# A change to a kernel

A Trainium2 kernel in Tile. Each change is traced through the code before it is run; then its result is given, and at the end why.

## The inputs

From the reference program:

~~~python
D_MODEL = 1024
BATCH = 1
SEQ = 1024
DEPTH = 1
N_MEM = 256
RET_HEADS = 4
RET_DV = D_MODEL // 2 // RET_HEADS
RET_DK = RET_DV // 2
RET_QK_W = RET_HEADS * RET_DK
RET_V_W = RET_HEADS * RET_DV
DIFF_HEADS = 4
DIFF_DH = D_MODEL // 2 // DIFF_HEADS // 2
DIFF_DV = 2 * DIFF_DH
DIFF_QK_W = DIFF_HEADS * 2 * DIFF_DH
DIFF_V_W = DIFF_HEADS * DIFF_DV
MIX_W = RET_V_W + DIFF_V_W
IN_COLS = 2 * RET_QK_W + 2 * RET_V_W + 2 * DIFF_QK_W + DIFF_V_W
XATTN_HEADS = 4
XATTN_DH = D_MODEL // XATTN_HEADS
D_FF = ((8 * D_MODEL // 3 + 127) // 128) * 128
RET_CHUNK = 128
Q_BLOCK = 128
ROPE_BASE = 10000.0
EPS = 1e-6
CHUNK = 64
N_MIXERS = 2
N_POOL_LAYERS = (DEPTH + N_MIXERS - 1) // N_MIXERS
N_GLA_LAYERS = DEPTH // N_MIXERS
POOL_WIDTH = D_MODEL
POOL_WINDOWS = (2, 4, 8, 16)
POOL_GROUPS = len(POOL_WINDOWS)
POOL_GROUP_DIM = POOL_WIDTH // POOL_GROUPS
GLA_HEADS = 4
GLA_KEY_WIDTH = D_MODEL // 2
GLA_VALUE_WIDTH = D_MODEL
GLA_HEAD_K = GLA_KEY_WIDTH // GLA_HEADS
def setup_inputs(seed=0):
    out = dict(first_inputs(seed))
    for name, value in second_inputs(seed + 1).items():
        if name != "x":
            out[name + "_2"] = value
    return out
def setup_inputs(seed=0):
    import zlib
    import numpy as np
    out = dict(_drawn_inputs(seed))
    spreads = {}
    factors = {'ffn1_norm': 4.518,
     'ret_out_norm': 7.858,
     'diff_lq1': 7.277,
     'diff_lk1': 8.0,
     'diff_out_norm': 5.625,
     'xattn_norm': 8.0,
     'mem_norm': 8.0,
     'ffn2_norm': 7.998,
     'norm_w_2': 4.281,
     'pool_group_b_2': 5.313,
     'final_norm_w_2': 7.99,
     'diff_lq2': 8.0,
     'diff_lk2': 8.0}
    for name, (base, spread) in spreads.items():
        noise = np.random.default_rng([zlib.crc32(name.encode()), seed]).standard_normal(out[name].shape)
        drawn = base * np.exp(spread * noise) if base else spread * noise
        out[name] = __import__('jax').numpy.asarray(drawn.astype(out[name].dtype))
    for name, factor in factors.items():
        out[name] = (out[name] * factor).astype(out[name].dtype)
    return out
~~~

## The kernel

This version passes the check below.

~~~python
import math
from contextlib import ExitStack
import numpy as np
import concourse.bass as bass
import concourse.tile as tile
from concourse import mybir
from concourse._compat import with_exitstack
F32 = mybir.dt.float32
F32R = mybir.dt.float32r
I32 = mybir.dt.int32
AF = mybir.ActivationFunctionType
ALU = mybir.AluOpType
AX = mybir.AxisListType.X
P = 128
D = 1024
S = 1024
NK = D // P
MEM0 = 5
X0 = 0
NPRE = 3
XA = 5
H2 = 512
NF = 22
NM = 256
EPS = 1e-6
GAINS = ["ffn1_norm", "mix_norm", "xattn_norm", "mem_norm", "ffn2_norm", "final_norm",
         "norm_w_2", "pool_group_b_2", "pool_scale_2", "final_norm_w_2"]
@with_exitstack
def block_kernel(ctx: ExitStack, tc: tile.TileContext, a: dict, out: bass.AP):
    nc = tc.nc
    V, A, T, G = nc.vector, nc.scalar, nc.tensor, nc.gpsimd
    const = ctx.enter_context(tc.tile_pool(name="const", bufs=1))
    sb = ctx.enter_context(tc.tile_pool(name="sb", bufs=1))
    ps = ctx.enter_context(tc.tile_pool(name="ps", bufs=1, space=bass.MemoryType.PSUM))
    dr = ctx.enter_context(tc.tile_pool(name="dr", bufs=1, space=bass.MemoryType.DRAM))
    cnt = [0]
    def nm(s):
        cnt[0] += 1
        return f"{s}_{cnt[0]}"
    TAGS = {"raw": 2, "A": 4, "B": 4, "g": 5, "acc": 4}
    ROLES = {"raw": "raw", "acc": "acc",
             "m": "A", "u2": "g",
             "g": "g", "hA": "A", "hB": "B",
             "p": "A", "aT": "B", "v": "B", "tab": "B", "tp": "g", "qs": "g", "oh": "acc",
             "xo": "A", "xp": "A", "xq": "B", "kv": "g",
             "pl": "A", "y": "B", "u": "g"}
    def pt(role, shape, dt=F32):
        tag = ROLES.get(role, role)
        return sb.tile([P] + shape, dt, tag=tag, bufs=TAGS[tag], name=nm(role))
    def b4(shape, dt=F32R):
        return sb.tile([P] + shape, dt, tag="b4", bufs=24, name=nm("b4"))
    def nt(shape=[H2], dt=F32):
        return sb.tile([P] + shape, dt, tag="nt", bufs=3, name=nm("nt"))
    def ty(n, dt=F32):
        tag, bufs = ("ty", 24) if n <= 4 else ("tz", 6)
        return sb.tile([P, n], dt, tag=tag, bufs=bufs, name=nm(tag))
    def acc_tile():
        return sb.tile([P, H2], F32, tag="acc", bufs=TAGS["acc"], name=nm("acc"))
    def rs_tile(n=H2):
        return sb.tile([P, n], F32, tag="rs", bufs=2, name=nm("rs"))
    def w4():
        return sb.tile([P, 1024], F32R, tag="w", bufs=10, name=nm("w"))
    def sc2():
        return ps.tile([P, 2, H2], F32, tag="sc", bufs=2, name=nm("sc"))
    def mm1():
        return ps.tile([P, H2], F32, tag="mm", bufs=2, name=nm("mm"))
    def ax1():
        return ps.tile([P, H2], F32, tag="ax", bufs=2, name=nm("ax"))
    def dram(shape, dt=F32):
        n = nm("dr")
        return dr.tile(shape, dt, tag=n, name=n)
    def dma(dst, src):
        dst, src = (t.bitcast(F32) if t.dtype == F32R else t for t in (dst, src))
        nc.sync.dma_start(dst, src)
    def cload(name, shape, pool=const):
        t = pool.tile(shape, F32, tag=name, name=name + "_sb")
        dma(t, a[name])
        return t
    def split(hi, lo, src):
        A.activation(hi, src, AF.Copy)
        V.tensor_tensor(lo, src, hi.bitcast(F32), op=ALU.subtract)
    def load_raw(src, role="raw"):
        r = pt(role, [1024])
        dma(r, src)
        return r
    def load_w(src, r=None):
        if r is None:
            r = load_raw(src)
        hi, lo = w4(), w4()
        split(hi, lo, r)
        return hi, lo
    def wcol(w, c):
        return w[0][:, tsl(c)], w[1][:, tsl(c)]
    PASS = ((0, 0), (0, 1), (1, 0))
    def mm3(o, pairs):
        n = len(pairs)
        for i, (w, x) in enumerate(pairs):
            for j, (p, q) in enumerate(PASS):
                T.matmul(o, w[p], x[q], start=(i == 0 and j == 0), stop=(i == n - 1 and j == 2))
    def rsqrt(v, n):
        i, y, t = ty(n, I32), ty(n), ty(n)
        V.tensor_scalar(i, v.bitcast(I32), 1, None, op0=ALU.arith_shift_right)
        V.tensor_scalar(y.bitcast(I32), i, -1.0, 1597463007.0, op0=ALU.mult, op1=ALU.add)
        for _ in range(3):
            V.scalar_tensor_tensor(t, v, -0.5, y, op0=ALU.mult, op1=ALU.mult)
            V.tensor_tensor(t, t, y, op=ALU.mult)
            V.scalar_tensor_tensor(y, t, 1.5, y, op0=ALU.add, op1=ALU.mult)
        return y
    def sums(acc, n):
        o = ax1()
        for j, t in enumerate(acc):
            for i in range(n):
                T.matmul(o[:, j * n + i:j * n + i + 1], t[:, tsl(i)], inv, start=True, stop=True)
        return o
    def rows(y, n, both=False):
        o = ax1()[:, :n * P]
        for t in range(n):
            tc.keep_in_program_order(T.matmul(o[:, tsl(t)], y[:, t:t + 1].to_broadcast([P, P]), ident, start=True, stop=True))
        r = rs_tile(n * P)
        A.activation(r, o, AF.Copy)
        return (r, o) if both else r
    def weave(a, na, b, nb):
        ia = ib = 0
        while ia < na or ib < nb:
            if ib >= nb or (ia < na and ia * nb <= ib * na):
                next(a, None)
                ia += 1
            else:
                next(b, None)
                ib += 1
        for g in (a, b):
            for _ in g:
                pass
    def sl(h):
        return slice(h * H2, (h + 1) * H2)
    def tsl(t):
        return slice(t * P, (t + 1) * P)
    gains = cload("gains", [P, 80])
    ones = const.tile([P, P], F32, tag="ones", name="ones")
    V.memset(ones, 1.0)
    inv = const.tile([P, 1], F32, tag="inv", name="inv")
    V.memset(inv, 1.0 / D)
    def gcol(name, d):
        c = GAINS.index(name) * 8 + d
        return gains[:, c:c + 1]
    class Norm:
        def __init__(self, gain, first=None):
            self.gain, self.first = gain, first
            self.t = [[None] * NK, [None] * NK]
            self.acc = [[None, None], [None, None]]
            self._rs = [None, None]
            self.rs1 = [None, None]
            self._nat = [None, None]
        def add(self, h, d, x, sq_pool=False):
            t = self.t[h][d] = b4([2, H2])
            g = self.gain(d)
            A.activation(t[:, 0, :], x, AF.Copy, scale=g)
            V.scalar_tensor_tensor(t[:, 1, :], x, g, t[:, 0, :].bitcast(F32), op0=ALU.mult, op1=ALU.subtract)
            q = nt() if d else acc_tile()
            if sq_pool:
                G.tensor_tensor(q, x, x, op=ALU.mult)
            else:
                A.activation(q, x, AF.Square)
            if d == 0:
                self.acc[h][0] = q
            if self.first:
                f = self.first(d)
                if d == 0:
                    acc = self.acc[h][1] = acc_tile()
                    V.tensor_scalar(acc, q, f, None, op0=ALU.mult)
                else:
                    acc = self.acc[h][1]
                    V.scalar_tensor_tensor(acc, q, f, acc, op0=ALU.mult, op1=ALU.add)
            if d:
                G.tensor_tensor(self.acc[h][0], self.acc[h][0], q, op=ALU.add)
        def nat_rs(self, h):
            if self._nat[h] is None:
                o = sums([t for t in self.acc[h] if t is not None], 4)
                n = 8 if self.first else 4
                v = ty(n)
                V.tensor_scalar(v[:, 0:4], o[:, 0:4], EPS, None, op0=ALU.add)
                if self.first:
                    V.scalar_tensor_tensor(v[:, 4:8], v[:, 0:4], EPS, o[:, 4:8], op0=ALU.mult, op1=ALU.add)
                y = rsqrt(v, n)
                z = sb.tile([P, n], F32, tag="rsn", bufs=3, name=nm("rsn"))
                V.tensor_copy(z, y)
                self.rs1[h] = z[:, 0:4]
                self._nat[h] = z[:, n - 4:n]
            return self._nat[h]
        def rs(self, h):
            if self._rs[h] is None:
                self._rs[h] = rows(self.nat_rs(h), 4)
            return self._rs[h]
        def nat(self, tt):
            return self.nat_rs(tt // 4)[:, tt % 4:tt % 4 + 1]
        def x(self, k, h, c=slice(0, H2)):
            t = self.t[h][k]
            return t[:, 0, c], t[:, 1, c]
    def nat_group(src, gi, xs, ntt, evac):
        w = [load_w(src[gi, q]) for q in range(4)]
        for tt in range(ntt):
            o = mm1()
            n = 0
            for k in range(NK):
                x = xs(k, tt)
                for p, q in ((0, 0), (1, 0), (0, 1)):
                    T.matmul(o, x[q], w[k // 2][p][:, (k % 2) * H2:(k % 2 + 1) * H2], start=(n == 0), stop=(n == 23))
                    n += 1
            evac(tt, o)
            yield
    def run(g):
        for _ in g:
            pass
    xT = [[None] * 4 for _ in range(2)]
    def xt(h, d):
        return xT[h][d // 2][:, d % 2, :]
    kT_d = dram([NK, 2, P, NM])
    v_d = dram([2, 2, P, D])
    memT = [b4([4, NM], F32) for _ in range(2)]
    wk_raw, wk0 = {}, (w4(), w4())
    r = pt("raw", [1024])
    for i in range(4):
        if i < 2:
            dma(r[:, sl(i)], a["wk"][0][:, sl(i)])
            split(wk0[0][:, sl(i)], wk0[1][:, sl(i)], r[:, sl(i)])
        dma(memT[i // 2][:, i % 2 * 2:i % 2 * 2 + 2], a["memT"][2 * i:2 * i + 2].rearrange("k p t -> p k t"))
    ident = cload("ident", [P, P])
    for t in range(1, 1 + NPRE):
        wk_raw[t] = load_raw(a["wk"][t], "raw" if t < 2 else "aT")
    mhi, mlo = [pt("m", [4, NM], F32R) for _ in range(2)], [pt("m", [4, NM], F32R) for _ in range(2)]
    for k in range(NK):
        x = memT[k // 4][:, k % 4, :]
        g = gcol("mem_norm", k)
        hi, lo = mhi[k // 4][:, k % 4, :], mlo[k // 4][:, k % 4, :]
        A.activation(hi, x, AF.Copy, scale=g)
        V.scalar_tensor_tensor(lo, x, g, hi.bitcast(F32), op0=ALU.mult, op1=ALU.subtract)
    def xm(k, c):
        return mhi[k // 4][:, k % 4, c], mlo[k // 4][:, k % 4, c]
    def mem_gen():
        macc = acc_tile()[:, :NM]
        for k in range(NK):
            x = memT[k // 4][:, k % 4, :]
            q = nt([NM]) if k else macc
            G.tensor_tensor(q, x, x, op=ALU.mult)
            if k:
                G.tensor_tensor(macc, macc, q, op=ALU.add)
        def evac(t, o):
            f = pt("u2", [2, NM])
            V.tensor_tensor(f, o.rearrange("p (t m) -> p t m", t=2), mrs.unsqueeze(1).to_broadcast([P, 2, NM]), op=ALU.mult)
            hi, lo = pt("u2", [2, NM], F32R), pt("u2", [2, NM], F32R)
            split(hi, lo, f)
            dma(kT_d[t:t + 2, 0].rearrange("t p m -> p t m"), hi)
            dma(kT_d[t:t + 2, 1].rearrange("t p m -> p t m"), lo)
        prev = None
        for t in range(0, NK, 2):
            o = mm1()
            for i in range(2):
                w = load_w(a["wk"][t + i], wk_raw.get(t + i)) if t + i else wk0
                mm3(o[:, i * NM:(i + 1) * NM], [(wcol(w, k), xm(k, slice(0, NM))) for k in range(NK)])
                if i == 0:
                    if t == 2:
                        o1 = sums([macc], 2)
                        mv = ty(2)
                        V.tensor_scalar(mv, o1[:, 0:2], EPS, None, op0=ALU.add)
                        mrn = rsqrt(mv, 2)
                    yield
            if t == 2:
                mrs = rows(mrn, 2)
                evac(*prev)
            if t:
                evac(t, o)
            prev = t, o
            yield
        for g in range(4):
            w = [load_w(a["wv"][g, q]) for q in range(2)]
            hi, lo = pt("u2", [2, NM], F32R), pt("u2", [2, NM], F32R)
            for tt in range(2):
                o = mm1()[:, :NM]
                n = 0
                for k in range(NK):
                    x = xm(k, tsl(tt))
                    for p, q in ((0, 0), (1, 0), (0, 1)):
                        T.matmul(o, x[q], w[k // 4][p][:, (k % 4) * NM:(k % 4 + 1) * NM], start=(n == 0), stop=(n == 23))
                        n += 1
                r = mrn[:, tt:tt + 1]
                A.activation(hi[:, tt, :], o, AF.Copy, scale=r)
                V.scalar_tensor_tensor(lo[:, tt, :], o, r, hi[:, tt, :].bitcast(F32), op0=ALU.mult, op1=ALU.subtract)
            for hl, t in ((0, hi), (1, lo)):
                dma(v_d[:, hl, :, g * NM:(g + 1) * NM].rearrange("t p e -> p t e"), t)
            yield
    mem = mem_gen()
    def ffn(nrm, wg, wu, wd, finish, between=()):
        def gu(fs, hmajor, role):
            w = {}
            hid = {f: [] for f in fs}
            for f, h in [(f, h) for h in range(2) for f in fs] if hmajor else [(f, h) for f in fs for h in range(2)]:
                if f not in w:
                    w[f] = load_w(wg[f]), load_w(wu[f])
                o = sc2()
                nrm.nat_rs(h)
                for j in range(2):
                    mm3(o[:, j, :], [(wcol(w[f][j], k), nrm.x(k, h)) for k in range(NK)])
                g, u = pt("g", [H2]), pt("g", [H2])
                r = nrm.rs(h)
                V.tensor_tensor(g, o[:, 0, :], r, op=ALU.mult)
                A.activation(g, g, AF.Silu)
                V.tensor_tensor(u, o[:, 1, :], r, op=ALU.mult)
                V.tensor_tensor(u, u, g, op=ALU.mult)
                t = pt(role, [2, H2], F32R)
                split(t[:, 0, :], t[:, 1, :], u)
                hid[f].append((t[:, 0, :], t[:, 1, :]))
                if hmajor:
                    for fn in between[len(hid[fs[0]]) + len(hid[fs[1]]) - 1:][:1]:
                        fn()
            return [(load_w(wd[f]), hid[f]) for f in fs]
        def down(blk, last):
            for h in range(2):
                for d in range(NK):
                    o = mm1() if d % 2 else ax1()
                    mm3(o, [(wcol(w, d), hid[h]) for w, hid in blk])
                    V.scalar_tensor_tensor(xt(h, d), o, 0.5, xt(h, d), op0=ALU.mult, op1=ALU.add)
                    if last:
                        finish(h, d)
        prev = None
        for b in range(NF // 2):
            now = gu([2 * b, 2 * b + 1], b == 0, "hA" if b % 2 else "hB")
            if prev is not None:
                down(prev, False)
            prev = now
        down(prev, True)
    def finisher(nrm, spill=None):
        def finish(h, d):
            nrm.add(h, d, xt(h, d))
            if spill is not None:
                dma(spill[d][:, sl(h)], xt(h, d))
        return finish
    def load_xT(h, src, js=range(4)):
        for j in js:
            xT[h][j] = b4([2, H2], F32)
            for e in range(2):
                dma(xT[h][j][:, e, :], src[2 * j + e][:, sl(h)])
    n1 = Norm(lambda d: gcol("ffn1_norm", d))
    def x_in(h, js=range(4)):
        load_xT(h, a["xT"], js)
        for j in js:
            for d in (2 * j, 2 * j + 1):
                n1.add(h, d, xt(h, d), d % 2 == 0)
    def mem_next(n):
        for _ in range(n):
            next(mem, None)
    for i in range(MEM0):
        next(mem)
        if 0 <= i - X0 < 4:
            x_in(0, [i - X0])
    nmix = Norm(lambda d: gcol("mix_norm", d))
    xs1 = [dram([P, S]) for _ in range(NK)]
    ffn(n1, a["w1g"], a["w1u"], a["w1d"], finisher(nmix, xs1),
        (lambda: mem_next(3), lambda: (x_in(1), mem_next(1)), lambda: mem_next(1), lambda: mem_next(9)))
    nxa = Norm(lambda d: gcol("xattn_norm", d))
    cmask = cload("cmask", [P, P])
    dgain = const.tile([P, 4], F32, tag="dgain", name="dgain_sb")
    dma(dgain, a["dgain"])
    V.tensor_scalar(dgain, dgain, 0.8, None, op0=ALU.mult)
    lv = pt("qs", [4, 64])
    for i in range(4):
        dma(lv[:, i, :], a["dlam"][i].partition_broadcast(P))
    lam = const.tile([P, 4], F32, tag="lam", name="lam_sb")
    le = ty(2)
    for i in range(2):
        lp = pt("qs", [64])
        V.tensor_tensor(lp, lv[:, 2 * i, :], lv[:, 2 * i + 1, :], op=ALU.mult)
        V.tensor_reduce(le[:, i:i + 1], lp, axis=AX, op=ALU.add)
    le2 = ty(2)
    A.activation(le2, le, AF.Exp)
    V.tensor_tensor(lam[:, 0:1], le2[:, 1:2], le2[:, 0:1], op=ALU.subtract)
    V.tensor_scalar(lam[:, 1:2], lam[:, 0:1], -0.2, None, op0=ALU.add)
    neglam = lam[:, 1:2]
    def xmix(k, tt):
        return nmix.x(k, tt // 4, tsl(tt % 4))
    dv_d = dram([8, P, H2])
    def evac_dv(tt, o):
        f = pt("tp", [H2])
        A.activation(f, o, AF.Copy, scale=nmix.nat(tt))
        dma(dv_d[tt], f)
    yd_d = [dram([2, P, S]) for _ in range(4)]
    dqk_d = [[dram([2, P, S]) for _ in range(2)] for _ in range(4)]
    def diff_proj(hd):
        w = [load_w(a["win_t"][j * 4 + hd]) for j in range(2)]
        for h in range(2):
            for j in range(2):
                o = mm1()
                nmix.nat_rs(h)
                mm3(o, [(wcol(w[j], k), nmix.x(k, h)) for k in range(NK)])
                f = pt("tp", [H2])
                V.scalar_tensor_tensor(f, o, 0.125 if j == 0 else 1.0, nmix.rs(h), op0=ALU.mult, op1=ALU.mult)
                hi, lo = pt("tp", [H2], F32R), pt("tp", [H2], F32R)
                split(hi, lo, f)
                dma(dqk_d[hd][j][0, :, sl(h)], hi)
                dma(dqk_d[hd][j][1, :, sl(h)], lo)
                yield
    def diff_attn(hd):
        qd, kd = dqk_d[hd]
        def load(h):
            q, k1, k2 = b4([2, H2]), b4([2, H2]), b4([2, H2])
            for t, src in ((k1, (kd, 0, kd, 0)), (q, (qd, 0, qd, 1)), (k2, (kd, 1, kd, 1))):
                for i in range(2):
                    dma(t[i * 64:i * 64 + 64], src[2 * i][src[2 * i + 1], :, sl(h)].rearrange("(c p) t -> p c t", c=2))
            return q, k1, k2
        qk = [load(0), load(1)]
        v = pt("v", [8, P])
        dma(v, dv_d[:, :, tsl(hd)].rearrange("t p e -> p t e"))
        oh, ss = [None] * 2, [None] * 2
        def weights(half, il):
            w = (half * 4 + il + 1) * P
            r = ty(2)
            pr, sm = [], []
            for c in range(2):
                o = sc2().rearrange("p b n -> p (b n)")
                for b in range(half + 1):
                    n = max(min(w - b * H2, H2), 256)
                    for ki in (1, 2):
                        T.matmul(o[:, b * H2:b * H2 + n], qk[half][0][:, c, tsl(il)], qk[b][ki][:, c, :n],
                                 start=(ki == 1), stop=(ki == 2))
                V.tensor_tensor(o[:, w - P:w], o[:, w - P:w], cmask, op=ALU.add)
                m, s = ty(1), ty(1)
                V.tensor_reduce(m, o[:, :w], axis=AX, op=ALU.max, negate=True)
                p = pt("p", [S])
                A.activation(p[:, :w], o[:, :w], AF.Exp, bias=m, accum_out=s)
                V.reciprocal(r[:, c:c + 1], s)
                pr.append(p)
                sm.append(s)
            r1 = ty(1)
            V.tensor_scalar(r1, r[:, 1:2], sm[0], neglam, op0=ALU.mult, op1=ALU.mult)
            V.scalar_tensor_tensor(pr[0][:, :w], pr[1][:, :w], r1, pr[0][:, :w], op0=ALU.mult, op1=ALU.add)
            return pr[0], r
        def turn(half, il, p, r):
            i = half * 4 + il
            aT = pt("aT", [S])
            for j0 in range(0, i + 1, 4):
                nj = min(4, i + 1 - j0)
                o = ax1()
                for j in range(nj):
                    T.transpose(o[:, tsl(j)], p[:, tsl(j0 + j)], ident)
                A.activation(aT[:, j0 * P:(j0 + nj) * P], o[:, :nj * P], AF.Copy)
            return aT, r
        def values(half, il, aT, r):
            i = half * 4 + il
            if il == 0:
                oh[half], ss[half] = pt("oh", [4, P]), ty(4)
            oo = ax1()
            for j in range(i + 1):
                T.matmul(oo[:, :P], aT[:, tsl(j)], v[:, j, :], start=(j == 0), stop=(j == i))
            A.activation(oh[half][:, il, :], oo[:, :P], AF.Copy, scale=r[:, 0:1])
            q = pt("qs", [P])
            A.activation(q, oh[half][:, il, :], AF.Square, accum_out=ss[half][:, il:il + 1])
        def close(half, il):
            if il < 3:
                return
            vv = ty(4)
            V.tensor_scalar(vv, ss[half], 1.0 / P, EPS, op0=ALU.mult, op1=ALU.add)
            y = rsqrt(vv, 4)
            for il in range(4):
                t = oh[half][:, il, :]
                V.tensor_scalar(t, t, y[:, il:il + 1], None, op0=ALU.mult)
        def store(half, il):
            if il < 3:
                return
            o = ax1()
            for il in range(4):
                T.transpose(o[:, tsl(il)], oh[half][:, il, :], ident)
            hi, lo = nt([H2], F32R), nt([H2], F32R)
            A.activation(hi, o, AF.Copy, scale=dgain[:, hd:hd + 1])
            V.scalar_tensor_tensor(lo, o, dgain[:, hd:hd + 1], hi.bitcast(F32), op0=ALU.mult, op1=ALU.subtract)
            dma(yd_d[hd][0, :, sl(half)], hi)
            dma(yd_d[hd][1, :, sl(half)], lo)
        return weights, turn, values, close, store
    qk_d, rv_d = dram([8, P, H2]), dram([8, P, H2])
    def evac_qk(tt, o):
        t = pt("tp", [8, 2, 32])
        A.activation(t.rearrange("p h c d -> p (h c d)"), o, AF.Copy, scale=nmix.nat(tt))
        tab = pt("tab", [2, 8, 2, 32])
        dma(tab, a["rot"][tt])
        u = pt("tp", [8, 2, 32])
        for c in range(2):
            V.tensor_tensor(u[:, :, c, :], t[:, :, 1 - c, :], tab[:, 1, :, c, :], op=ALU.mult)
        V.tensor_tensor(t, t, tab[:, 0], op=ALU.mult)
        V.tensor_tensor(u, u, t, op=ALU.add)
        dma(qk_d[tt], u.rearrange("p h c d -> p (h c d)"))
    def evac_rv(tt, o):
        f = pt("tp", [H2])
        A.activation(f, o, AF.Copy, scale=nmix.nat(tt))
        dma(rv_d[tt], f)
    run(diff_proj(0))
    run(nat_group(a["win_n"], 3, xmix, 8, evac_dv))
    def attn_gen():
        units = [(hd, u) for hd in range(4) for u in range(8)]
        heads, x = {}, {}
        for n in range(len(units) + 4):
            for stage in range(5):
                m = n - stage
                if not 0 <= m < len(units):
                    continue
                hd, u = units[m]
                if hd not in heads:
                    heads[hd] = diff_attn(hd)
                half, il = u // 4, u % 4
                fn = heads[hd][stage]
                if stage == 0:
                    x[m] = fn(half, il)
                elif stage < 3:
                    x[m] = fn(half, il, *x[m])
                else:
                    fn(half, il)
            yield
    def proj_gen():
        yield from diff_proj(1)
        yield from diff_proj(2)
        yield from diff_proj(3)
        yield from nat_group(a["win_n"], 0, xmix, 8, evac_qk)
        yield from nat_group(a["win_n"], 1, xmix, 8, evac_rv)
    weave(attn_gen(), 36, proj_gen(), 28)
    rc = b4([2, H2], F32)
    rmask, rgain = rc[:, 0, :], rc[:, 1, :]
    dma(rgain, a["rgain"].partition_broadcast(P))
    dma(rmask, a["rmask"])
    gch = const.tile([P, 2], F32, tag="gch", name="gch_sb")
    dma(gch, a["gch"])
    qd2 = b4([2, 2, 2, P], F32)
    G.memset(qd2, 0.0)
    yr = [None, None]
    gts = [None] * 4
    def evac_rg(tt, o):
        if tt % 2 == 0:
            gts[tt // 2] = pt(("aT", "v", "tab", "aT")[tt // 2], [2, H2])
        f = gts[tt // 2][:, tt % 2, :]
        A.activation(f, o, AF.Silu, scale=nmix.nat(tt))
        V.tensor_tensor(f, f, rgain, op=ALU.mult)
    def ret_gen():
        qkv, kz, inn, os_ = [None] * 8, [None] * 8, [None] * 8, [None] * 8
        ss, R = [None, None], [None]
        def load(tt):
            qkv[tt] = pt("p", [2, H2])
            dma(qkv[tt][:, 0, :], qk_d[tt])
            dma(qkv[tt][:, 1, :], rv_d[tt])
        def turn(tt):
            o = ax1()
            for j in range(4):
                T.transpose(o[:, tsl(j)], qkv[tt][:, 0, tsl(j)], ident)
            qd = qd2[:, tt % 2]
            ov = o.rearrange("p (j n) -> p j n", n=P)
            V.tensor_copy(qd[0:64, :, 0, :], ov[0:64, 0:2, :])
            V.tensor_copy(qd[64:128, :, 1, :], ov[64:128, 0:2, :])
            kz[tt] = pt("tp", [256])
            A.activation(kz[tt], o[:, 256:512], AF.Copy)
        def inner(tt):
            qd = qd2[:, tt % 2]
            o = ax1()
            for j in range(2):
                T.matmul(o[:, j * 256:(j + 1) * 256], kz[tt][:, tsl(j)], qd[:, j].rearrange("p h n -> p (h n)"), start=True, stop=True)
            inn[tt] = pt("tp", [H2])
            V.tensor_tensor(inn[tt], o, rmask, op=ALU.mult)
        def outer(tt):
            half, tl = tt // 4, tt % 4
            qd = qd2[:, tt % 2]
            if tl == 0:
                ss[half] = ty(16)
            oo = sc2()[:, 0, :]
            for h in range(4):
                T.matmul(oo[:, tsl(h)], inn[tt][:, tsl(h)], qkv[tt][:, 1, tsl(h)], start=True, stop=(tt == 0))
                if tt > 0:
                    T.matmul(oo[:, tsl(h)], qd[:, h // 2, h % 2, :], R[0][:, h // 2, :], start=False, stop=True)
            if tt < 7:
                kv = ax1()
                Rn = pt("tp", [2, P])
                for j in range(2):
                    T.matmul(kv[:, j * 256:(j + 1) * 256], qkv[tt][:, 0, 256 + j * P:256 + (j + 1) * P],
                             qkv[tt][:, 1, j * 256:(j + 1) * 256], start=True, stop=True)
                    for c in range(2):
                        cs = slice(c * 64, c * 64 + 64)
                        src = kv[cs, j * 256 + c * P:j * 256 + (c + 1) * P]
                        if tt == 0:
                            V.tensor_copy(Rn[cs, j, :], src)
                        else:
                            V.scalar_tensor_tensor(Rn[cs, j, :], R[0][cs, j, :], gch[cs, j:j + 1], src, op0=ALU.mult, op1=ALU.add)
                R[0] = Rn
            os_[tt] = acc_tile()
            A.activation(os_[tt], oo, AF.Copy)
            for h in range(4):
                q = pt("qs", [P])
                A.activation(q, os_[tt][:, tsl(h)], AF.Square, accum_out=ss[half][:, tl * 4 + h:tl * 4 + h + 1])
        def close(tt):
            half, tl = tt // 4, tt % 4
            if tl < 3:
                return
            yr[half] = [(b4([2, H2]), b4([2, H2])) for _ in range(2)]
            vv = ty(16)
            V.tensor_scalar(vv, ss[half], 1.0 / P, EPS, op0=ALU.mult, op1=ALU.add)
            y = rsqrt(vv, 16)
            for tt in range(tt - 3, tt + 1):
                for h in range(4):
                    c = (tt % 4) * 4 + h
                    V.scalar_tensor_tensor(os_[tt][:, tsl(h)], os_[tt][:, tsl(h)], y[:, c:c + 1], gts[tt // 2][:, tt % 2, tsl(h)],
                                           op0=ALU.mult, op1=ALU.mult)
        def store(tt):
            half = tt // 4
            for tt in range(tt - 3, tt + 1):
                o = ax1()
                for h in range(4):
                    T.transpose(o[:, tsl(h)], os_[tt][:, tsl(h)], ident)
                for j in range(2):
                    hi, lo = yr[half][j]
                    src = o[:, j * 256:(j + 1) * 256].rearrange("p (h n) -> p h n", n=P)
                    A.activation(hi[:, :, tsl(tt % 4)], src, AF.Copy)
                    V.tensor_tensor(lo[:, :, tsl(tt % 4)], src, hi[:, :, tsl(tt % 4)].bitcast(F32), op=ALU.subtract)
        stages = (load, turn, inner, outer, close)
        for n in range(8 + len(stages) - 1):
            for i in reversed(range(len(stages))):
                if 0 <= n - i < 8:
                    stages[i](n - i)
                    if i == 4 and (n - i) % 4 == 3:
                        yield
                        store(n - i)
            yield
    def proj_add(pieces, xs, h, d, o):
        mm3(o, [(wcol(w, d), x) for w, x in zip(pieces, xs)])
        V.tensor_tensor(xt(h, d), o, xt(h, d), op=ALU.add)
    def yd_load(h):
        yd = []
        for hd in range(4):
            t = b4([2, H2])
            for hl in range(2):
                dma(t[:, hl, :], yd_d[hd][hl, :, sl(h)])
            yd.append((t[:, 0, :], t[:, 1, :]))
        load_xT(h, xs1)
        return yd
    def out_gen():
        yield from nat_group(a["win_n"], 2, xmix, 8, evac_rg)
        w = [load_w(a["wout"][4 + j]) for j in range(4)]
        for h in range(2):
            yd = yd_load(h)
            for d in range(NK):
                proj_add(w, yd, h, d, mm1())
                if d % 2:
                    yield
    weave(ret_gen(), 14, out_gen(), 16)
    fin = finisher(nxa)
    wo_r = [load_w(a["wout"][j]) for j in range(4)]
    for h in range(2):
        for d in range(NK):
            proj_add(wo_r, [(yr[h][j // 2][0][:, j % 2, :], yr[h][j // 2][1][:, j % 2, :]) for j in range(4)],
                     h, d, mm1() if d % 2 else ax1())
            fin(h, d)
    nf2 = Norm(lambda d: gcol("ffn2_norm", d))
    fin2 = finisher(nf2)
    wq, wo, kts, vts, xq, xo = {}, {}, {}, {}, {}, {}
    def xa_q(n):
        hd, h = n // 2, n % 2
        if h == 0:
            wq[hd] = [load_w(a["wq"][2 * hd + j]) for j in range(2)]
        xq[n] = []
        for j in range(2):
            t = pt("xq", [2, H2], F32R)
            o = mm1()
            nxa.nat_rs(h)
            mm3(o, [(wcol(wq[hd][j], k), nxa.x(k, h)) for k in range(NK)])
            f = nt()
            V.scalar_tensor_tensor(f, o, 1.0 / 16, nxa.rs(h), op0=ALU.mult, op1=ALU.mult)
            split(t[:, 0, :], t[:, 1, :], f)
            xq[n].append(t)
            yield
    def xa_attn(n):
        hd, h = n // 2, n % 2
        if h == 0:
            kts[hd], vts[hd] = [], []
            for hl in range(2):
                k = pt("kv", [2, NM], F32R)
                dma(k, kT_d[2 * hd:2 * hd + 2, hl].rearrange("j p m -> p j m"))
                v = pt("kv", [2, NM], F32R)
                dma(v, v_d[:, hl, :, hd * NM:(hd + 1) * NM].rearrange("t p e -> p t e"))
                kts[hd].append(k), vts[hd].append(v)
        kt, vt, q = kts[hd], vts[hd], xq[n]
        pT = [pt("xp", [2, H2], F32R) for _ in range(2)]
        def weights(tp):
            o = sc2()
            m, s, r = ty(2), ty(2), ty(2)
            for e in range(2):
                t = tsl(tp * 2 + e)
                i = 0
                for j in range(2):
                    for x, y in PASS:
                        T.matmul(o[:, 0, e * NM:(e + 1) * NM], q[j][:, x, t], kt[y][:, j, :], start=(i == 0), stop=(i == 5))
                        i += 1
            V.tensor_reduce(m, o[:, 0, :].rearrange("p (e m) -> p e m", e=2), axis=AX, op=ALU.max, negate=True)
            p = nt([2, NM])
            for e in range(2):
                A.activation(p[:, e, :], o[:, 0, e * NM:(e + 1) * NM], AF.Exp, bias=m[:, e:e + 1], accum_out=s[:, e:e + 1])
            V.reciprocal(r, s)
            for e in range(2):
                V.tensor_scalar(p[:, e, :], p[:, e, :], r[:, e:e + 1], None, op0=ALU.mult)
            return p
        def turn(tp, p):
            o = ax1()
            for e in range(2):
                for mt in range(2):
                    T.transpose(o[:, mt * 256 + e * P:mt * 256 + (e + 1) * P], p[:, e, tsl(mt)], ident)
            dst = slice(tp * 256, tp * 256 + 256)
            src = o.rearrange("p (m t) -> p m t", m=2)
            A.activation(pT[0][:, :, dst], src, AF.Copy)
            V.tensor_tensor(pT[1][:, :, dst], src, pT[0][:, :, dst].bitcast(F32), op=ALU.subtract)
        p0 = weights(0)
        yield
        p1 = weights(1)
        yield
        turn(0, p0)
        yield
        turn(1, p1)
        yield
        xo[n] = []
        for j in range(2):
            t = pt("xo", [2, H2], F32R)
            o = ax1()
            mm3(o, [((vt[0][:, mt, tsl(j)], vt[1][:, mt, tsl(j)]), (pT[0][:, mt, :], pT[1][:, mt, :])) for mt in range(2)])
            split(t[:, 0, :], t[:, 1, :], o)
            xo[n].append(t)
        yield
    def xa_o(n, last):
        hd, h = n // 2, n % 2
        if h == 0:
            wo[hd] = [load_w(a["wo"][2 * hd + j]) for j in range(2)]
        for d in range(NK):
            proj_add(wo[hd], [(t[:, 0, :], t[:, 1, :]) for t in xo[n]], h, d, mm1() if last and d % 2 else mm1())
            if last:
                fin2(h, d)
            yield
    run(xa_q(0))
    for n in range(8):
        def fill():
            if n < 7:
                yield from xa_q(n + 1)
            if n > 0:
                yield from xa_o(n - 1, n == 7)
        weave(xa_attn(n), XA, fill(), (2 if n < 7 else 0) + (8 if n else 0))
    run(xa_o(7, True))
    gfg = const.tile([P, 8], F32, tag="gfg", name="gfg_sb")
    V.tensor_tensor(gfg, gains[:, 40:48], gains[:, 48:56], op=ALU.mult)
    gf2 = const.tile([P, 8], F32, tag="gf2", name="gf2_sb")
    V.tensor_tensor(gf2, gains[:, 40:48], gains[:, 40:48], op=ALU.mult)
    npl = Norm(lambda d: gfg[:, d:d + 1], lambda d: gf2[:, d:d + 1])
    xs2 = [dram([P, S]) for _ in range(NK)]
    ffn(nf2, a["w2g"], a["w2u"], a["w2d"], finisher(npl, xs2))
    ptab = cload("ptab", [P, 64])
    yp = [[None] * NK, [None] * NK]
    ysp = [dram([P, 2, H2]) for _ in range(4)]
    def pool_weights(g):
        wg = [load_w(a["pin"][8 + 2 * g + j]) for j in range(2)]
        wu = [load_w(a["pin"][2 * g + j]) for j in range(2)]
        r = pt("raw", [1024])
        dma(r[:, :H2], a["gw"][g].rearrange("p k d -> p (k d)"))
        gw = w4()
        split(gw[:, :H2], gw[:, H2:], r[:, :H2])
        return wg, wu, [gw[:, c].rearrange("p (k d) -> p k d", k=2) for c in (sl(0), sl(1))]
    def pool_in(g, h, wg, wu, carry):
        o = sc2()
        npl.nat_rs(h)
        for j in range(2):
            mm3(o[:, j, :], [(wcol(wg[j], k), npl.x(k, h)) for k in range(NK)])
        rs = npl.rs(h)
        sg = [acc_tile(), acc_tile()]
        for j in range(2):
            V.tensor_tensor(sg[j], o[:, j, :], rs, op=ALU.mult)
            A.activation(sg[j], sg[j], AF.Silu)
        pooled = []
        for j in range(2):
            o = mm1()
            mm3(o, [(wcol(wu[j], k), npl.x(k, h)) for k in range(NK)])
            u = pt("u", [16 + H2])
            if h == 0:
                V.memset(u[:, 0:16], 0.0)
            else:
                V.tensor_copy(u[:, 0:16], carry[j])
            V.tensor_tensor(u[:, 16:], o, rs, op=ALU.mult)
            if h == 0:
                carry[j] = ty(16)
                V.tensor_copy(carry[j], u[:, H2:])
            s = u
            for l in range(g + 1):
                st = 1 << l
                s2 = pt("u", [16 + H2])
                lo = 2 * st - 1
                V.tensor_tensor(s2[:, lo:], s[:, lo:], s[:, lo - st:16 + H2 - st], op=ALU.add)
                s = s2
            pf = pt("u", [H2])
            V.scalar_tensor_tensor(pf, s[:, 16:], 1.0 / (2 << g), u[:, 16:], op0=ALU.mult, op1=ALU.subtract)
            if h == 0:
                V.tensor_tensor(pf[:, 0:16], s[:, 16:32], ptab[:, g * 16:(g + 1) * 16], op=ALU.mult)
                V.tensor_tensor(pf[:, 0:16], pf[:, 0:16], u[:, 16:32], op=ALU.subtract)
            t = pt("pl", [2, H2], F32R)
            split(t[:, 0, :], t[:, 1, :], pf)
            pooled.append((t[:, 0, :], t[:, 1, :]))
        return sg, pooled
    def pool_out(g, h, gw, sg, pooled):
        gh, gl = gw
        for j in range(2):
            ct = 2 * g + j
            o = ax1()
            mm3(o, [((gh[:, kt, tsl(j)], gl[:, kt, tsl(j)]), pooled[kt]) for kt in range(2)])
            V.scalar_tensor_tensor(sg[j], o, gcol("pool_group_b_2", ct), sg[j], op0=ALU.add, op1=ALU.mult)
            sc = gcol("pool_scale_2", ct)
            if ct < 4:
                t = b4([2, H2])
            elif h == 0:
                t = pt("y", [2, H2], F32R)
            else:
                t = pt("pl", [2, H2], F32R)
            A.activation(t[:, 0, :], sg[j], AF.Copy, scale=sc)
            V.scalar_tensor_tensor(t[:, 1, :], sg[j], sc, t[:, 0, :].bitcast(F32), op0=ALU.mult, op1=ALU.subtract)
            if h and ct >= 4:
                dma(ysp[ct - 4], t)
            yp[h][ct] = (t[:, 0, :], t[:, 1, :])
    prev = None
    for g in range(4):
        wg, wu, gw = pool_weights(g)
        carry = [None, None]
        for h in range(2):
            now = (g, h, gw) + pool_in(g, h, wg, wu, carry)
            if prev is not None:
                pool_out(*prev)
            prev = now
    r1, ysq, fw = {}, {}, {}
    def out_init(h):
        load_xT(h, xs2)
        if h:
            for ct in range(4, 8):
                t = b4([2, H2])
                dma(t, ysp[ct - 4])
                yp[1][ct] = (t[:, 0, :], t[:, 1, :])
    def out_proj(h, c0, n, d):
        c = slice(c0, c0 + n)
        if d not in fw:
            fw[d] = load_w(a["pout"][d])
        z = xt(h, d)[:, c]
        o = (mm1() if d % 2 else ax1())[:, :n]
        mm3(o, [(wcol(fw[d], k), (yp[h][k][0][:, c], yp[h][k][1][:, c])) for k in range(NK)])
        if h not in r1:
            r1[h] = rows(npl.rs1[h], 4)
        V.scalar_tensor_tensor(z, z, gcol("final_norm", d), r1[h][:, c], op0=ALU.mult, op1=ALU.mult)
        if c0 + n == H2:
            del fw[d]
        V.tensor_tensor(z, o, z, op=ALU.add)
        q = (nt() if d else acc_tile())[:, :n]
        A.activation(q, z, AF.Square)
        if d in (0, 6, 7):
            ysq[h, c0, d] = q
        else:
            G.tensor_tensor(ysq[h, c0, 0], ysq[h, c0, 0], q, op=ALU.add)
        if d >= 5:
            A.activation(z, z, AF.Copy, scale=gcol("final_norm_w_2", d))
    def out_norm(h, c0, n):
        m = n // P
        o = ax1()
        for i in range(m):
            for d in (0, 6, 7):
                T.matmul(o[:, i:i + 1], ysq[h, c0, d][:, tsl(i)], inv, start=(d == 0), stop=(d == 7))
        v = ty(m)
        V.tensor_scalar(v, o[:, :m], EPS, None, op0=ALU.add)
        return rsqrt(v, m)
    def out_store(h, c0, n, y):
        y = rows(y, n // P, True)
        c = slice(c0, c0 + n)
        for j in (0, 3, 1, 2):
            for d in (2 * j, 2 * j + 1):
                z = xt(h, d)[:, c]
                if d >= 5:
                    G.tensor_tensor(z, z, y[0], op=ALU.mult)
                else:
                    V.scalar_tensor_tensor(z, z, gcol("final_norm_w_2", d), y[1], op0=ALU.mult, op1=ALU.mult)
            cc = slice(h * H2 + c0, h * H2 + c0 + n)
            (nc.sync if j < 2 or not c0 else A).dma_start(out[2 * j:2 * j + 2, :, cc].rearrange("d p s -> p d s"), xT[h][j][:, :, c])
    Q2 = H2 // 2
    out_init(0)
    out_proj(0, 0, H2, 0)
    pool_out(*prev)
    for d in range(1, NK):
        out_proj(0, 0, H2, d)
    out_init(1)
    for d in range(NK + 3):
        if d < NK:
            out_proj(1, 0, Q2, d)
        if d == 1:
            y = out_norm(0, 0, H2)
        if d == 2:
            out_store(0, 0, H2, y)
        if d == NK:
            y = out_norm(1, 0, Q2)
        if d >= 3:
            out_proj(1, Q2, Q2, d - 3)
        if d == NK:
            out_store(1, 0, Q2, y)
    out_store(1, Q2, Q2, out_norm(1, Q2, Q2))
def _tables():
    f = np.float32
    lg = np.log(1.0 - 2.0 ** (-5.0 - np.arange(4, dtype=np.float64)))
    n = np.arange(P)
    inv = 1.0 / (10000.0 ** (np.arange(0, 64, 2, dtype=f) / f(64)))
    ang = (np.arange(S, dtype=f)[:, None] * inv[None, :].astype(f)).astype(f)
    cos, sin = np.cos(ang.astype(np.float64)), np.sin(ang.astype(np.float64))
    rot = np.zeros((8, P, 2, 8, 2, 32))
    for h in range(4):
        qs = np.exp((n + 1.0) * lg[h])
        ks = 0.125 * np.exp((P - 1.0 - n) * lg[h])
        for b, sc in ((0, qs), (1, ks)):
            for t in range(8):
                c, s = cos[t * P:(t + 1) * P], sin[t * P:(t + 1) * P]
                for z in range(2):
                    rot[t, :, 0, b * 4 + h, z] = c * sc[:, None]
                    rot[t, :, 1, b * 4 + h, z] = (s if z else -s) * sc[:, None]
    rmask = np.zeros((P, 4, P))
    gch = np.zeros((P, 2))
    for h in range(4):
        rmask[:, h] = np.where(n[:, None] <= n[None, :], np.exp(-P * lg[h]), 0.0)
        gch[(h % 2) * 64:(h % 2) * 64 + 64, h // 2] = np.exp(P * lg[h])
    cmask = np.where(n[:, None] >= n[None, :], 0.0, -1e30)
    ptab = np.zeros((P, 4, 16))
    for g in range(4):
        ptab[:, g] = 1.0 / np.minimum(np.arange(1, 17), 2 << g)
    return {"rot": rot.reshape(8, P, 2, 8, 2, 32).astype(f), "rmask": rmask.reshape(P, H2).astype(f),
            "gch": gch.astype(f), "cmask": cmask.astype(f), "ptab": ptab.reshape(P, 64).astype(f),
            "ident": np.eye(P, dtype=f)}
def _layout(i):
    c = np.ascontiguousarray
    def cols(w):
        k, n = w.shape
        return c(w.reshape(NK, P, n // P, P).transpose(2, 1, 0, 3)).reshape(n // P, P, 1024)
    def groups(w):
        k, n = w.shape
        return c(w.reshape(4, 2, P, n // H2, H2).transpose(3, 0, 2, 1, 4)).reshape(n // H2, 4, P, 1024)
    def rows(w):
        return c(w.reshape(-1, P, 1024))
    i = {k: np.asarray(v) for k, v in i.items()}
    r = dict(_tables())
    r["gains"] = c(np.concatenate([i[n].reshape(NK, P) for n in GAINS]).T)
    r["memT"] = c(i["mem"][0].T).reshape(NK, P, NM)
    r["xT"] = c(i["x"][0].T).reshape(NK, P, S)
    wkv = i["xattn_wkv"][0]
    r["wk"] = cols(wkv[:, :D])
    r["wv"] = c(wkv[:, D:].reshape(2, 4, P, 4, NM).transpose(3, 0, 2, 1, 4)).reshape(4, 2, P, 1024)
    for j in ("1", "2"):
        r[f"w{j}g"], r[f"w{j}u"] = cols(i[f"ffn{j}_w_gate"][0]), cols(i[f"ffn{j}_w_up"][0])
        r[f"w{j}d"] = rows(i[f"ffn{j}_w_down"][0])
    win = i["w_in"][0]
    r["win_t"] = cols(win[:, 1536:2560])
    r["win_n"] = groups(np.concatenate([win[:, :1536], win[:, 2560:]], axis=1))
    r["rgain"] = c(i["ret_out_norm"].reshape(512))
    r["dgain"] = c(i["diff_out_norm"].reshape(4, P).T)
    r["dlam"] = c(np.concatenate([i["diff_lq1"], i["diff_lk1"], i["diff_lq2"], i["diff_lk2"]]))
    r["wout"], r["wq"], r["wo"] = rows(i["w_out"][0]), cols(i["xattn_wq"][0]), rows(i["xattn_wo"][0])
    r["pin"], r["pout"] = cols(i["pool_in_w_2"][0]), cols(i["pool_out_w_2"][0])
    r["gw"] = c(i["pool_group_w_2"][0].reshape(4, 2, P, 256).transpose(0, 2, 1, 3))
    return r
def kernel(**inputs):
    import concourse.bacc as bacc
    from concourse.bass_utils import run_bass_kernel_spmd
    nc = bacc.Bacc("TRN2", target_bir_lowering=False, num_devices=1)
    arrays, args = {}, {}
    for name, v in _layout(inputs).items():
        arrays[f"in_{name}"] = v
        args[name] = nc.dram_tensor(f"in_{name}", v.shape, mybir.dt.from_np(v.dtype), kind="ExternalInput").ap()
    out = nc.dram_tensor("out_0", (NK, P, S), F32, kind="ExternalOutput").ap()
    with tile.TileContext(nc) as tc:
        block_kernel(tc, args, out)
    r = run_bass_kernel_spmd(nc, [arrays], core_ids=[0])
    return np.ascontiguousarray(r.results[0]["out_0"].reshape(D, S).T).reshape(1, S, D)
~~~

## The check

Each version is built for the chip and then run in the instruction-level simulator with its race detector on. The run must end, and the outputs must be finite and agree with the reference within bounds. A version can fail by a data race, a semaphore race, a deadlock, NaN or inf, wrong values, a read of memory that it has not written, or a refusal by the build. The simulator fills memory that was never written with NaN and refuses most reads of bytes that still belong to an earlier tile. Tile gives a tile its slot at its first write; tiles of one tag take their slots in the order in which the code first writes them, while other ready work may be reordered; a deadlock over slots is found when the kernel is built.

## Change 1, to the kernel above

~~~diff
--- before.py
+++ after.py
@@ -15,9 +15,9 @@
 D = 1024
 S = 1024
 NK = D // P
-MEM0 = 5
+MEM0 = 4
 X0 = 0
-NPRE = 3
+NPRE = 1
 XA = 5
 H2 = 512
 NF = 22
@@ -106,11 +106,13 @@
             V.tensor_tensor(t, t, y, op=ALU.mult)
             V.scalar_tensor_tensor(y, t, 1.5, y, op0=ALU.add, op1=ALU.mult)
         return y
-    def sums(acc, n):
+    def sums(acc, n, pin=False):
         o = ax1()
         for j, t in enumerate(acc):
             for i in range(n):
-                T.matmul(o[:, j * n + i:j * n + i + 1], t[:, tsl(i)], inv, start=True, stop=True)
+                x = T.matmul(o[:, j * n + i:j * n + i + 1], t[:, tsl(i)], inv, start=True, stop=True)
+                if pin:
+                    tc.keep_in_program_order(x)
         return o
     def rows(y, n, both=False):
         o = ax1()[:, :n * P]
@@ -219,21 +221,21 @@
     memT = [b4([4, NM], F32) for _ in range(2)]
     wk_raw, wk0 = {}, (w4(), w4())
     r = pt("raw", [1024])
+    mhi, mlo = [pt("m", [4, NM], F32R) for _ in range(2)], [pt("m", [4, NM], F32R) for _ in range(2)]
     for i in range(4):
         if i < 2:
             dma(r[:, sl(i)], a["wk"][0][:, sl(i)])
             split(wk0[0][:, sl(i)], wk0[1][:, sl(i)], r[:, sl(i)])
         dma(memT[i // 2][:, i % 2 * 2:i % 2 * 2 + 2], a["memT"][2 * i:2 * i + 2].rearrange("k p t -> p k t"))
+        for k in (2 * i, 2 * i + 1):
+            x = memT[k // 4][:, k % 4, :]
+            g = gcol("mem_norm", k)
+            hi, lo = mhi[k // 4][:, k % 4, :], mlo[k // 4][:, k % 4, :]
+            A.activation(hi, x, AF.Copy, scale=g)
+            V.scalar_tensor_tensor(lo, x, g, hi.bitcast(F32), op0=ALU.mult, op1=ALU.subtract)
     ident = cload("ident", [P, P])
     for t in range(1, 1 + NPRE):
         wk_raw[t] = load_raw(a["wk"][t], "raw" if t < 2 else "aT")
-    mhi, mlo = [pt("m", [4, NM], F32R) for _ in range(2)], [pt("m", [4, NM], F32R) for _ in range(2)]
-    for k in range(NK):
-        x = memT[k // 4][:, k % 4, :]
-        g = gcol("mem_norm", k)
-        hi, lo = mhi[k // 4][:, k % 4, :], mlo[k // 4][:, k % 4, :]
-        A.activation(hi, x, AF.Copy, scale=g)
-        V.scalar_tensor_tensor(lo, x, g, hi.bitcast(F32), op0=ALU.mult, op1=ALU.subtract)
     def xm(k, c):
         return mhi[k // 4][:, k % 4, c], mlo[k // 4][:, k % 4, c]
     def mem_gen():
@@ -259,7 +261,7 @@
                 mm3(o[:, i * NM:(i + 1) * NM], [(wcol(w, k), xm(k, slice(0, NM))) for k in range(NK)])
                 if i == 0:
                     if t == 2:
-                        o1 = sums([macc], 2)
+                        o1 = sums([macc], 2, True)
                         mv = ty(2)
                         V.tensor_scalar(mv, o1[:, 0:2], EPS, None, op0=ALU.add)
                         mrn = rsqrt(mv, 2)
@@ -344,7 +346,7 @@
         load_xT(h, a["xT"], js)
         for j in js:
             for d in (2 * j, 2 * j + 1):
-                n1.add(h, d, xt(h, d), d % 2 == 0)
+                n1.add(h, d, xt(h, d), h == 1 and d % 2 == 0)
     def mem_next(n):
         for _ in range(n):
             next(mem, None)
@@ -355,7 +357,7 @@
     nmix = Norm(lambda d: gcol("mix_norm", d))
     xs1 = [dram([P, S]) for _ in range(NK)]
     ffn(n1, a["w1g"], a["w1u"], a["w1d"], finisher(nmix, xs1),
-        (lambda: mem_next(3), lambda: (x_in(1), mem_next(1)), lambda: mem_next(1), lambda: mem_next(9)))
+        (lambda: mem_next(2), lambda: (x_in(1), mem_next(1)), lambda: mem_next(1), lambda: mem_next(9)))
     nxa = Norm(lambda d: gcol("xattn_norm", d))
     cmask = cload("cmask", [P, P])
     dgain = const.tile([P, 4], F32, tag="dgain", name="dgain_sb")
~~~

### Trace

1. The diff, hunk by hunk.
   - `MEM0` 5→4 and `NPRE` 3→1: fewer `next(mem)` calls before the FFN, and only `wk_raw[1]` is preloaded (tag `raw`; tag `B` is no longer used for preloads).
   - `sums` gains `pin`: the matmuls into an `ax` bank are handed to `tc.keep_in_program_order`.
   - `mhi`/`mlo` (tag `A`, 4 slots) and their casts move into the load loop, ahead of `ident` and the preload.
   - `sums([macc], 2, True)`: the pinned form, used once.
   - `n1.add(..., h == 1 and d % 2 == 0)`: squares of half 0 move from GpSimd to ScalarE.
   - First `between` entry: `mem_next(3)`→`mem_next(2)`.

2. Moved casts. Does any read precede its write? `gains` is loaded by `cload` earlier, and `gcol` is defined earlier. Trip i=0 loads memT[0][:, 0:2] and then casts k=0,1; i=1 loads [:, 2:4] and casts k=2,3; i=3 loads memT[1][:, 2:4] and casts k=6,7. The casts of each trip read exactly the two columns loaded on that trip by `dma(memT[i // 2][:, i % 2 * 2:...])`. All four `m` tiles fit the four slots of tag `A`. `ident` is first needed in `rows`, after its `cload`. Nothing is wrong here.

3. `NPRE`=1. The loop runs for t=1 only, role `raw`. Tag `raw` has 2 slots: `r` for wk[0] and wk_raw[1]. For t≥2, `wk_raw.get(t + i)` is None and `load_w` calls `load_raw`, which takes the next `raw` slot once wk[0]'s splits are done. Those splits depend only on loads. Tag `B` is now empty until the FFN's four `hB` tiles, which fit its 4 slots.

4. `pin`. `T.matmul(...)` is bound to `x` and passed on, the same form as in `rows`. The pinned matmuls read `macc`, which GpSimd completes from memT before any later mem work, and `inv`, set by a memset. Their program position is after t=2's first `mm3`, and nothing they need comes later in the code.

5. The squares of half 0. `A.activation(q, x, AF.Square)` writes F32 SBUF from SBUF, legal on ScalarE. `q` is an `nt` tile, or an `acc` tile for d=0; its consumer, the GpSimd add, is unchanged. Tag `acc` holds macc, n1.acc[0][0] and later n1.acc[1][0]: three of four slots. This place is sound.

6. Yield count of `mem_gen`. For t in 0,2,4,6 there is one `yield` inside `if i == 0:` and one after `prev = t, o`, hence:
   - #1, #2 for t=0; #3, #4 for t=2; #5, #6 for t=4; #7, #8 for t=6; #9 to #12 for the four `wv` groups.
   - `mrs = rows(mrn, 2)` runs on the way to #4. Its readers are the `evac` calls: evac(0) and evac(2) before #4, evac(4) before #6, evac(6) before #8.
   - The startup loop now ends at #4, with x_in(0) fully issued for j=0..3, since i runs 0..3 and `X0` is 0.

7. The FFN's first block has `hmajor` true. Its units run (f0,h0), (f1,h0), (f0,h1), (f1,h1). The index `len(hid[fs[0]]) + len(hid[fs[1]]) - 1` is 0,1,2,3 after them.
   - After unit 1: `mem_next(2)` gives #5, #6 (evac(4)).
   - After unit 2: `x_in(1)`, then `mem_next(1)` gives #7, which stops half way through t=6.
   - Unit 3, (f0,h1): `nrm.rs(1)` is called for the first time.
   - After unit 3: `mem_next(1)` gives #8, which contains evac(6).
   - After unit 4: `mem_next(9)` runs the `wv` groups to the end.
   
   Previously #5 came in the startup loop and #6 to #8 after unit 1, so evac(6) came before unit 3. That order has now flipped.

8. Does the flip matter for a tag? `rs_tile` uses tag `rs`, `bufs=2`. First writes in code order:
   - mrs (before #4): slot 0.
   - n1.rs(0), in unit 1: slot 1. It is cached in `_rs[0]` and read in every later block for h=0, up to the last of the 11 blocks.
   - n1.rs(1), in unit 3: this needs a third slot or a release.
   
   Slot 1 cannot be released: later blocks still multiply by rs(0). Slot 0 is released only after every accessor of mrs, the last being evac(6)'s `V.tensor_tensor(f, o.rearrange(...), mrs.unsqueeze(1)...)`, which now stands after unit 3 in the code.

9. Could reordering bring evac(6) ahead of the write of rs(1)? evac(6) writes `f = pt("u2", [2, NM])`, tag `g`. Unit 3 has, earlier in the code, `g, u = pt("g", [H2]), pt("g", [H2])`, the same tag, and its first write is `V.tensor_tensor(g, o[:, 0, :], r, op=ALU.mult)` with r = rs(1). Tiles of one tag are first written in code order, so evac(6)'s `f` must follow unit 3's `g`. The cycle is:
   - rs(1)'s `A.activation(r, o, AF.Copy)` waits for mrs's slot;
   - mrs's release waits for evac(6);
   - evac(6)'s `f` waits for its turn after unit 3's `g` in tag `g`;
   - unit 3's `g` reads rs(1).
   
   No schedule within those rules breaks it. Is the tag's free count perhaps larger? `rs_tile` fixes `bufs=2`, and both slots are held by tiles with pending readers.

10. Remaining places. PSUM `mm`: t=6's `o` is held across unit 3, but unit 3 uses `sc` and `ax`, so one `mm` bank held adds no cycle. Tag `w`: the pair of t=6's first weight is consumed in #7; f0 and f1 gate/up hold 8 of the 10 tiles through unit 4, leaving 2 for one mem pair at a time, as the code order needs. The `m` tiles in tag `A` end with #12 inside block 0, before block 1's `hA` tiles.

11. Weighing: the casts, the pin, the engine move and the preload hold up. The shifted generator step leaves mrs with a reader after the first write of the third `rs` tile, while only two slots exist. This does not depend on timing and is met at scheduling, before any value is computed. The forecast is a slot deadlock found by the build.

Verdict before the run: it deadlocks (chance of passing: 3 in 100).

### Result

The version deadlocked.

~~~text
DeadlockException: Deadlock detected!
Tile rs_144_765 (needed by I-766, InstActivation from kernel.py::122) is waiting for a slot of tag 'rs' of pool 'sb' (bufs=2); all of that tag's slots are held by rs_52_316, rs_88_448.
Tile w_180_1018 (needed by I-1020, InstActivation from kernel.py::80) is waiting for a slot of tag 'w' of pool 'sb' (bufs=10); all of that tag's slots are held by w_157_872, w_158_873, w_160_878, w_161_879, w_167_942, w_168_943, w_170_948, w_171_949, w_177_1012, w_178_1013.
Tile mm_165_911 (needed by I-912, InstMatmult from kernel.py::285) is waiting for a slot of tag 'mm' of pool 'ps' (bufs=2); all of that tag's slots are held by mm_130_655, mm_164_884.
Tile raw_189_1086 (needed by I-1087, InstDMACopy from kernel.py::74) is waiting for a slot of tag 'raw' of pool 'sb' (bufs=2); all of that tag's slots are held by raw_179_1016, raw_186_1080.
If the tiles on a line above must be live at the same time, raise bufs= for their tag or give some of them another tag.
  line 971, in kernel: with tile.TileContext(nc) as tc:
~~~

## Trying a fix

Steps 7 to 9 found this fault: rs_144 is n1.rs(1), while rs_52 (mrs) and rs_88 (n1.rs(0)) hold both slots. A repair can put evac(6), in mem_gen's eighth step, before unit 3. Four steps after unit 1 do so and keep MEM0 = 4.

~~~diff
--- before.py
+++ after.py
@@ -358,5 +358,5 @@
     xs1 = [dram([P, S]) for _ in range(NK)]
     ffn(n1, a["w1g"], a["w1u"], a["w1d"], finisher(nmix, xs1),
-        (lambda: mem_next(2), lambda: (x_in(1), mem_next(1)), lambda: mem_next(1), lambda: mem_next(9)))
+        (lambda: mem_next(4), lambda: (x_in(1), mem_next(1)), lambda: mem_next(1), lambda: mem_next(9)))
     nxa = Norm(lambda d: gcol("xattn_norm", d))
     cmask = cload("cmask", [P, P])
~~~

Steps #5 to #8 now follow unit 1, so every reader of mrs precedes rs(1), which can take its slot. From #6 on the placement is that of the passing kernel; only #5 moves behind unit 1. There f0 holds four of ten w tiles, leaving room for each pair, and both mm slots are free after evac(2). The remaining risk is a fault in the pinned sums or the moved casts that the deadlock hid; it looks small. Chance of passing: 91 in 100.

The patched version passed the check.

The run confirms that the recount cures the fault under the check; the patched version was not run on a chip. `MEM0 = 4` stays, and #5 now stands behind unit 1. Given up is the change's wish to keep #7 and #8 out of the stretch after unit 1. By the count, `mem_next(3)` would also put #8 before unit 3, as 4 + 3 + 1 = 8, but it was not run. No other place needs mending.

## Why change 1 failed

The case turns on the check's stated rule that tiles of one tag are first written in the order in which the code writes them. An evacuation later in the code therefore cannot overtake an earlier tile of its own tag, even when its inputs are ready. Before the change, 5 + 3 = 8 generator steps stood ahead of unit 2, so the last reader of `mrs` preceded the third `rs` tile in the code.

On a chip. The build stops while the instructions are being ordered, so no program exists and nothing reaches a chip.

The trace in hindsight. The forecast was right, and steps 7 to 9 decided it. Step 1 is loose in one place: only the even-`d` squares of half 0 move to ScalarE, since the odd ones ran there already. The message confirms the two holders of `rs`; it does not print the order within tag `g`, which rests on the code and the stated rule. Step 10 is wrong that `f0`'s gate and up tiles stay held through unit 4: their last use is unit 3's matmuls, so only `f1`'s four are needed in unit 4; the verdict does not rest on it. Step 10 cleared `mm` and `w` as causes; they do appear in the message, but likely as waits that follow from the `rs` cycle. The patched version keeps the moved casts, `NPRE = 1`, the pinned `sums` and the ScalarE squares, and it passes with all of them together.

To carry over. When yields of an interleaved generator are shifted, recount them against the consumer's units, and find each slot-limited tile whose last reader now stands in code after the tile that needs its slot. Such a reader may still be scheduled first; it deadlocks when something it needs, such as its output's turn in a shared tag, waits in turn for the tile that needs the slot.
